# A change to a kernel

A Trainium2 kernel in Tile for eight cores. Each change is traced through the code before it is run; then its result is given, and at the end why.

## The inputs

From the reference program:

~~~python
D_MODEL = 1024
BATCH = 1
SEQ = 512
DEPTH = 1
D_POOL = D_MODEL // 2
POOL_WINDOWS = (2, 4, 8, 16)
POOL_GROUP = D_POOL // len(POOL_WINDOWS)
D_GLA_V = D_MODEL // 2
GLA_HEADS = 4
GLA_DK = (D_GLA_V // 2) // GLA_HEADS
GLA_DV = D_GLA_V // GLA_HEADS
GLA_RANK = 16
GATE_NORM = 16.0
GLA_CHUNK = 64
D_IN = D_POOL + 2 * GLA_HEADS * GLA_DK + 2 * D_GLA_V + 2 * GLA_RANK
N_EXPERTS = 32
N_GROUPS = 4
EXPERTS_PER_GROUP = N_EXPERTS // N_GROUPS
TOP_K = 2
D_FF = 512
MOE_BLOCK = 512
EPS = 1e-6
kernel_name = "hybrid_pool_gla_groupmoe_adaln_encoder"
_drawn_inputs = setup_float32
def setup_float32(seed: int = 0) -> dict:
    key = jax.random.key(0)
    ks = jax.random.split(key, 20)
    f32 = jnp.float32
    nrm = lambda k, shape, scale: jax.random.normal(k, shape, f32) * scale
    L, D = DEPTH, D_MODEL
    return {
        "x": nrm(ks[0], (BATCH, SEQ, D), 1.0),
        "c": nrm(ks[1], (BATCH, D), 1.0),
        "w_mod": nrm(ks[2], (L, D, 6 * D), 0.5 * D ** -0.5),
        "b_mod": nrm(ks[3], (L, 6 * D), 0.02),
        "w_in": nrm(ks[4], (L, D, D_IN), D ** -0.5),
        "w_pool": nrm(ks[5], (L, len(POOL_WINDOWS), POOL_GROUP, POOL_GROUP), POOL_GROUP ** -0.5),
        "pool_scale": 1.0 + nrm(ks[6], (L, D_POOL), 0.02),
        "w_gk_up": nrm(ks[7], (L, 2, GLA_RANK, GLA_HEADS * GLA_DK), GLA_RANK ** -0.5),
        "b_gk": nrm(ks[8], (L, 2, GLA_HEADS * GLA_DK), 0.1),
        "gla_norm_g": 1.0 + nrm(ks[9], (L, GLA_DV), 0.02),
        "w_out": nrm(ks[10], (L, D, D), D ** -0.5),
        "w_router": nrm(ks[11], (D, N_EXPERTS), D ** -0.5),
        "b_router": nrm(ks[12], (N_EXPERTS,), 0.01),
        "w1": nrm(ks[13], (L, N_EXPERTS, D, D_FF), D ** -0.5),
        "w3": nrm(ks[14], (L, N_EXPERTS, D, D_FF), D ** -0.5),
        "w2": nrm(ks[15], (L, N_EXPERTS, D_FF, D), D_FF ** -0.5),
        "final_g": 1.0 + nrm(ks[16], (D,), 0.02),
    }
def setup_float32(seed=0):
    import zlib
    import numpy as np
    out = dict(_drawn_inputs(seed))
    spreads = {}
    factors = {'pool_scale': 5.452, 'b_gk': 4.255, 'gla_norm_g': 4.331, 'final_g': 2.869}
    for name, (base, spread) in spreads.items():
        noise = np.random.default_rng([zlib.crc32(name.encode()), seed]).standard_normal(out[name].shape)
        drawn = base * np.exp(spread * noise) if base else spread * noise
        out[name] = __import__('jax').numpy.asarray(drawn.astype(out[name].dtype))
    for name, factor in factors.items():
        out[name] = (out[name] * factor).astype(out[name].dtype)
    return out
def setup_inputs():
    return {k: jnp.asarray(v).astype(jnp.bfloat16) for k, v in setup_float32(0).items()}
~~~

## The kernel

This version passes the check below. Parts that the changes do not touch are left out, as marked.

~~~python
import numpy as np
import concourse.bass as bass
from concourse import mybir
from concourse.kernels.custom_comms.operand import get_peer_info
from concourse.libnrt import PhysicalAddress
from concourse.replica_groups import logical_to_physical_core_id
A8 = ("core_a", "core_b", "hbm")
G8 = [list(range(8))]
bf = mybir.dt.bfloat16
f32 = mybir.dt.float32
i32 = mybir.dt.int32
u32 = mybir.dt.uint32
AF = mybir.ActivationFunctionType
OP = mybir.AluOpType
AX = mybir.AxisListType
CAP = 64
EPS = 1e-6
def input_shard_spec():
    return {
        "c": (None, A8),
        "w_mod": (None, A8, None),
        "w1": (None, A8, None, None),
        "w3": (None, A8, None, None),
        "w2": (None, A8, None, None),
    }
def _np_bf16(a):
    return np.asarray(a, dtype=np.float32).astype(mybir.dt.np(bf))
CONST = {}
def _const_table():
    cols = []
    off = 0
    def add(name, a):
        nonlocal off
        full = np.zeros((128, a.shape[1]), np.float32)
        full[: a.shape[0]] = a
        CONST[name] = (off, a.shape[1])
        cols.append(full)
        off += a.shape[1]
    p = np.arange(128)
    add("ident", np.eye(128))
    add("maskU", (p[:, None] <= p[None, :]) * 1.0)
    add("tri", ((p[:64, None] < (p[None, :] % 64)) * 1.0))
    sel = np.zeros((128, 32))
    for R in range(8):
        for i in range(16):
            sel[R * 16 + i, (R % 2) * 16 + i] = 1
    add("sel", sel)
    add("pair", ((p[:, None] % 64) == (p[None, :] % 64)) * 1.0)
    add("slots", np.tile(np.arange(1, CAP + 1)[None], (128, 1)))
    uj = np.zeros((128, 56))
    for e in range(4):
        for t in range(7):
            uj[:, e * 7 + t] = CAP * (t + 1)
            uj[:, 28 + e * 7 + t] = e
    add("uj", uj)
    add("io32", np.tile(np.arange(32)[None], (128, 1)))
    add("iog", np.tile((np.arange(32) // 8)[None], (128, 1)))
    return np.concatenate(cols, 1)
def _sel_table():
    out = np.zeros((32, 2176), np.float32)
    for v in range(4):
        for jj in range(4):
            o = (v * 4 + jj) * 128
            out[v * 8 + jj, o:o + 64] = 1
            out[v * 8 + 4 + jj, o + 64:o + 128] = 1
    out[0, 2048:2112] = 1
    out[1, 2112:2176] = 1
    return out
MCOLS = 770
def _core_table():
    out = np.zeros((8, 128, MCOLS), np.float32)
    for r in range(8):
        h, s = r // 2, r % 2
        w = (2, 4, 8, 16)[h]
        t = np.arange(256) + 256 * s
        lo = np.clip(t - w // 2, 0, 511)
        hi = np.clip(t - w // 2 + w - 1, 0, 511)
        cnt = (hi - lo + 1).astype(np.float32)
        def blk(src):
            m = ((src[:, None] >= lo[None]) & (src[:, None] <= hi[None])) / cnt[None]
            return m - (src[:, None] == t[None])
        out[r, :, 0:256] = blk(256 * s + np.arange(128))
        out[r, :, 256:512] = blk(256 * s + 128 + np.arange(128))
        out[r, :8, 512:768] = blk(256 - 8 * s + np.arange(8))
        out[r, :64, 768] = s
        out[r, 64:, 768] = 1 - s
        out[r, :64, 769] = 0
        out[r, 64:, 769] = 1
    return out.reshape(8 * 128, MCOLS)
def kernel(tc, ins, outs):
    nc = tc.nc
    V, S, P, T, SY = nc.vector, nc.scalar, nc.gpsimd, nc.tensor, nc.sync
    ctab_np = _const_table()
    NCOL = ctab_np.shape[1]
    ctab = nc.inline_tensor(_np_bf16(ctab_np), name="ctab")
    ctab2 = nc.inline_tensor(_np_bf16(_sel_table()), name="ctab2")
    mtab = nc.inline_tensor(_np_bf16(_core_table()), name="mtab")
    import contextlib
    with contextlib.ExitStack() as st:
        pp = st.enter_context(tc.psum_pool(name="ps", bufs=8))
        pool = st.enter_context(tc.sbuf_pool(name="sb", bufs=1))
        cnt = [0]
        early = contextlib.ExitStack()
        cur = [early.enter_context(tc.sbuf_pool(name="early", bufs=1))]
        MAIN = {"ct", "idf", "ones", "pairf", "epst", "wrf", "rbb", "iouf", "onesf", "wz", "x1", "fgb", "brb", "xo", "wrg", "hTf"}
        def sb(shape, dt, name):
            keep = name in MAIN or name[:3] in ("vec", "w1_", "w3_", "w2_")
            return (pool if keep else cur[0]).tile(shape, dt, name=name)
        def ps(shape=(128, 512), dt=f32):
            cnt[0] += 1
            return pp.tile(list(shape), dt, name=f"ps{cnt[0]}", tag="b")
        x = ins["x"][0]
        pid_s = SY.partition_id()
        hs = SY.snap(pid_s // 2)
        ss_ = SY.snap(pid_s % 2)
        pid_p = P.partition_id()
        hp = P.snap(pid_p // 2)
        cs = sb([128, 1], bf, "cs")
        SY.dma_start(out=cs[:], in_=ins["c"].rearrange("a b -> b a"))
        wm = sb([128, 6144], bf, "wm")
        wmod = ins["w_mod"][0]
        SY.dma_start(out=wm[:, 0:2048], in_=wmod[:, 0:2048])
        ct = sb([128, NCOL], bf, "ct")
        SY.dma_start(out=ct[:, 0:128], in_=ctab[:, 0:128])
        def C(name, rows=128):
            o, n = CONST[name]
            return ct[0:rows, o:o + n]
        xh = sb([128, 2, 1024], bf, "xh")
        for t in range(2):
            SY.dma_start(out=xh[:, t], in_=x[bass.ds(ss_ * 256 + t * 128, 128), :])
        xl = sb([8, 1024], bf, "xl")
        SY.dma_start(out=xl[:], in_=x[bass.ds(256 - ss_ * 8, 8), :])
        bm = sb([48, 128], bf, "bm")
        SY.dma_start(out=bm[:], in_=ins["b_mod"][0].rearrange("(j p) -> j p", p=128))
        win = ins["w_in"][0].rearrange("(k p) n -> p k n", p=128)
        wr_ = sb([128, 8, 32], bf, "wr_")
        SY.dma_start(out=wr_[:], in_=win[:, :, 2048:2080])
        wkk = sb([128, 8, 128], bf, "wkk")
        SY.dma_start(out=wkk[:, :, 0:64], in_=win[:, :, bass.ds(hs * 64 + 768, 64)])
        wgk = sb([32, 128], bf, "wgk")
        P.memset(wgk[:], 0.0)
        gk = ins["w_gk_up"][0]
        P.dma_start(out=wgk[0:16, 0:64], in_=gk[0][:, bass.ds(hp * 64, 64)])
        P.dma_start(out=wgk[16:32, 64:128], in_=gk[1][:, bass.ds(hp * 64, 64)])
        bgk = sb([128, 1], bf, "bgk")
        bg = ins["b_gk"][0].unsqueeze(2)
        for d_ in range(2):
            P.dma_start(out=bgk[d_ * 64:d_ * 64 + 64], in_=bg[d_][bass.ds(hp * 64, 64)])
        wqq = sb([128, 8, 128], bf, "wqq")
        SY.dma_start(out=wqq[:, :, 0:64], in_=win[:, :, bass.ds(hs * 64 + 512, 64)])
        wvu = sb([128, 8, 256], bf, "wvu")
        SY.dma_start(out=wvu[:, :, 0:128], in_=win[:, :, bass.ds(hs * 128 + 1024, 128)])
        SY.dma_start(out=wvu[:, :, 128:256], in_=win[:, :, bass.ds(hs * 128, 128)])
        SY.dma_start(out=ct[:, 128:NCOL], in_=ctab[:, 128:NCOL])
        wg = sb([128, 8, 128], bf, "wg")
        SY.dma_start(out=wg[:], in_=win[:, :, bass.ds(hs * 128 + 1536, 128)])
        mt = sb([128, MCOLS], bf, "mt")
        SY.dma_start(out=mt[:], in_=mtab[bass.ds(pid_s * 128, 128), :])
        wpl = sb([128, 128], bf, "wpl")
        SY.dma_start(out=wpl[:], in_=ins["w_pool"][0][bass.ds(hs, 1)].rearrange("a c d -> (a c) d"))
        ng = sb([128, 1], bf, "ng")
        P.dma_start(out=ng[:], in_=ins["gla_norm_g"].rearrange("a b -> b a"))
        psc = sb([128, 1], bf, "psc")
        P.dma_start(out=psc[:], in_=ins["pool_scale"].rearrange("a b -> b a")[bass.ds(hp * 128, 128)])
        for q in range(4):
            SY.dma_start(out=wm[:, 2048 + q * 1024:3072 + q * 1024], in_=wmod[:, 2048 + q * 1024:3072 + q * 1024])
        ct2 = sb([32, 2176], bf, "ct2")
        SY.dma_start(out=ct2[:], in_=ctab2[:, :])
        fgl = sb([2, 512], bf, "fgl")
        P.dma_start(out=fgl[:], in_=ins["final_g"].rearrange("(e f) -> e f", e=2))
        brt = sb([1, 32], bf, "brt")
        P.dma_start(out=brt[:], in_=ins["b_router"].rearrange("(a e) -> a e", a=1))
        wo = sb([128, 2, 1024], bf, "wo")
        for j in range(2):
            SY.dma_start(out=wo[:, j], in_=ins["w_out"][0][bass.ds(hs * 128 + j * 512, 128), :])
        xo = sb([128, 512], bf, "xo")
        xv = x.rearrange("(s t S i) (e f) -> e S t s i f", s=2, t=2, S=8, e=2)
        for dh in range(2):
            for t in range(2):
                SY.dma_start(out=xo[dh * 64 + t * 32:dh * 64 + t * 32 + 32, :],
                             in_=xv[dh][bass.ds(pid_s, 1)][:, t].rearrange("S s i f -> (S s) i f"))
        wrt = sb([128, 8, 32], bf, "wrt")
        SY.dma_start(out=wrt[:], in_=ins["w_router"].rearrange("(k p) e -> p k e", p=128))
        W1 = sb([128, 4, 8, 512], bf, "w1_")
        W3 = sb([128, 4, 8, 512], bf, "w3_")
        W2 = sb([128, 4, 4, 1024], bf, "w2_")
        w1 = [W1[:, e] for e in range(4)]
        w3 = [W3[:, e] for e in range(4)]
        w2 = [W2[:, e] for e in range(4)]
        pieces = []
        for pr in range(2):
            for e in (2 * pr, 2 * pr + 1):
                for k in range(8):
                    pieces.append((w1[e][:, k], ins["w1"][0, e][k * 128:(k + 1) * 128, :]))
                for k in range(8):
                    pieces.append((w3[e][:, k], ins["w3"][0, e][k * 128:(k + 1) * 128, :]))
            for f in range(4):
                for e in (2 * pr, 2 * pr + 1):
                    for hf in range(2):
                        cs_ = slice(hf * 512, (hf + 1) * 512)
                        pieces.append((w2[e][:, f, cs_], ins["w2"][0, e][f * 128:(f + 1) * 128, cs_]))
        def bulk(n, gate=None):
            last = None
            for _ in range(min(n, len(pieces))):
                d_, s_ = pieces.pop(0)
                if last is None:
                    if gate is not None:
                        P.tensor_copy(out=d_[0:1, 0:1], in_=gate)
                    last = SY.dma_start(out=d_, in_=s_)
                else:
                    with tc.issue_after(last.ins if hasattr(last, "ins") else last):
                        last = SY.dma_start(out=d_, in_=s_)
        idn = C("ident")
        idf = sb([128, 128], f32, "idf")
        P.tensor_copy(out=idf[:], in_=idn)
        maskU = C("maskU")
        P.tensor_copy(out=wkk[:, :, 64:128], in_=wkk[:, :, 0:64])
        P.tensor_copy(out=wqq[:, :, 64:128], in_=wqq[:, :, 0:64])
        maskL = sb([128, 128], bf, "maskL")
        P.tensor_scalar(out=maskL[:], in0=maskU, scalar1=-1.0, scalar2=1.0, op0=OP.mult, op1=OP.add)
        ones = sb([128, 128], bf, "ones")
        P.memset(ones[:], 1.0)
        epst = sb([128, 1], f32, "epst")
        P.memset(epst[:], EPS)
        pairf = sb([128, 128], f32, "pairf")
        P.tensor_copy(out=pairf[:], in_=C("pair"))
        bgf = sb([128, 2], f32, "bgf")
        P.tensor_scalar(out=bgf[:, 0:1], in0=bgk[:], scalar1=-1.0, scalar2=None, op0=OP.mult)
        ngf = sb([128, 2], f32, "ngf")
        P.tensor_scalar(out=ngf[:, 0:1], in0=ng[:], scalar1=1.0, scalar2=None, op0=OP.mult)
        P.tensor_copy(out=ngf[:, 1:2], in_=psc[:])
        mkf = sb([128, 2], f32, "mkf")
        P.tensor_copy(out=mkf[:], in_=mt[:, 768:770])
        onesf = sb([128, 256], f32, "onesf")
        P.memset(onesf[:], 1.0)
        wrf = sb([128, 8, 32], f32, "wrf")
        P.tensor_copy(out=wrf[:], in_=wrt[:])
        def inst(i):
            return i.ins if hasattr(i, "ins") else i
        def rsqrt_mean(dst, ssum, n):
            r = dst.shape[0]
            q = S.activation(out=dst, in_=ssum, func=AF.Sqrt, scale=1.0 / n, bias=epst[0:r, :])
            V.reciprocal(out=dst, in_=dst)
            return q
        iouf = sb([128, 64], f32, "iouf")
        P.tensor_copy(out=iouf[:, 0:32], in_=C("io32"))
        P.tensor_copy(out=iouf[:, 32:64], in_=C("iog"))
        wz = sb([128, 512], bf, "wz")
        V.memset(wz[:], 0.0)
        pwz = ps()
        def warm(n, src):
            for _ in range(n):
                T.matmul(pwz[:], wz[:, 0:128], src, start=True, stop=True)
        def sigmoid_exp(dst, src, tmp, scale=-1.0):
            S.activation(out=tmp, in_=src, func=AF.Exp, scale=scale)
            V.tensor_scalar(out=tmp, in0=tmp, scalar1=1.0, scalar2=None, op0=OP.add)
            V.reciprocal(out=dst, in_=tmp)
        cf = sb([128, 4], f32, "cf")
        spd = sb([128, 1], f32, "spd")
        ch = sb([128, 2], bf, "ch")
        sigmoid_exp(cf[:, 1:2], cs[:], cf[:, 0:1])
        V.tensor_tensor(out=cf[:, 2:3], in0=cf[:, 1:2], in1=cs[:], op=OP.mult)
        S.activation(out=spd[:], in_=cf[:, 0:1], func=AF.Sqrt)
        V.tensor_copy(out=ch[:, 0:1], in_=cf[:, 2:3])
        V.tensor_tensor(out=cf[:, 3:4], in0=cf[:, 2:3], in1=ch[:, 0:1], op=OP.subtract)
        V.tensor_copy(out=ch[:, 1:2], in_=cf[:, 3:4])
        modc = sb([128, 48], f32, "modc")
        def exchange(*items):
            with tc.collective(replica_groups=G8, shared_outs=[o for o, _, _ in items], sems=len(items)) as cc:
                incs = [cc.remote_dma_broadcast_einops(o, i, remote_sem=q, **kw) for (o, i, kw), q in zip(items, cc.sems)]
                for (o, _, _), q, n in zip(items, cc.sems, incs):
                    cc.wait_inc(q, n, acquire=[o])
        AG = {"repeat": "R p f -> S p R f"}
        A2A = {"rearrange": "R P S F -> S P R F"}
        def mod_part(j0, j1, nm):
            n = j1 - j0
            pm = ps([128, n, 2])
            for j in range(n):
                T.matmul(pm[:, j], wm[:, (j0 + j) * 128:(j0 + j + 1) * 128], ch[:], start=True, stop=True)
            mp = sb([128, n, 2], f32, nm + "p")
            V.tensor_copy(out=mp[:], in_=pm[:])
            mq = sb([128, n], f32, nm + "q")
            V.tensor_tensor(out=mq[:], in0=mp[:, :, 0], in1=mp[:, :, 1], op=OP.add)
            mg = sb([128, 8, n], f32, nm + "g")
            return mg, mq
        def mod_fin(j0, j1, mg, eng):
            if eng is V:
                V.tensor_reduce(out=modc[:, j0:j1], in_=mg[:].rearrange("p r j -> p j r"), axis=AX.X, op=OP.add)
                V.tensor_tensor(out=modc[:, j0:j1], in0=modc[:, j0:j1], in1=bmt[:, j0:j1], op=OP.add)
            else:
                n = j1 - j0
                eng.tensor_tensor(out=mg[:, 0:4], in0=mg[:, 0:4], in1=mg[:, 4:8], op=OP.add)
                eng.tensor_tensor(out=mg[:, 0:2], in0=mg[:, 0:2], in1=mg[:, 2:4], op=OP.add)
                eng.tensor_tensor(out=mg[:, 0], in0=mg[:, 0], in1=mg[:, 1], op=OP.add)
                eng.tensor_tensor(out=modc[:, j0:j1], in0=mg[:, 0], in1=bmt[:, j0:j1], op=OP.add)
        mga, mqa = mod_part(0, 16, "ma")
        exchange((mga[:], mqa[:], AG))
        warm(5, wm[:, 0:512])
        pbm = ps([128, 48], bf)
        T.transpose(pbm[:], bm[:], idn[0:48, 0:48])
        bmt = sb([128, 48], f32, "bmt")
        V.tensor_copy(out=bmt[:], in_=pbm[:])
        V.tensor_scalar(out=bmt[:, 8:16], in0=bmt[:, 8:16], scalar1=1.0, scalar2=None, op0=OP.add)
        V.tensor_scalar(out=bmt[:, 32:40], in0=bmt[:, 32:40], scalar1=1.0, scalar2=None, op0=OP.add)
        warm(5, xh[:, 1, 0:512])
        ssq = sb([128, 4], f32, "ssq")
        P.memset(ssq[:], 1.0)
        xn = sb([128, 2, 1024], bf, "xn")
        xnl = sb([8, 1024], bf, "xnl")
        S.activation(out=xn[:, 0], in_=xh[:, 0], func=AF.Square, accum_out=ssq[:, 0:1])
        V.scalar_tensor_tensor(out=xn[:, 1], in0=xh[:, 1], scalar=1.0, in1=xh[:, 1], op0=OP.mult, op1=OP.mult, accum_out=ssq[:, 1:2])
        S.activation(out=xnl[:], in_=xl[:], func=AF.Square, accum_out=ssq[0:8, 2:3])
        rst = sb([128, 4], f32, "rst")
        rst_q = rsqrt_mean(rst[:, 0:3], ssq[:, 0:3], 1024)
        with tc.issue_after(inst(rst_q)):
            S.activation(out=spd[:], in_=cf[:, 0:1], func=AF.Softplus)
        for t in range(2):
            V.tensor_scalar(out=xn[:, t], in0=xh[:, t], scalar1=rst[:, t:t + 1], scalar2=None, op0=OP.mult)
        V.tensor_scalar(out=xnl[:], in0=xl[:], scalar1=rst[0:8, 2:3], scalar2=None, op0=OP.mult)
        mod_fin(0, 16, mga, V)
        hT = sb([128, 8, 264], bf, "hT")
        for k in range(8):
            pt = ps([128, 264], bf)
            for t in range(2):
                T.transpose(pt[:, t * 128:(t + 1) * 128], xn[:, t, k * 128:(k + 1) * 128], idn)
            T.transpose(pt[:, 256:264], xnl[:, k * 128:(k + 1) * 128], idn[0:8, 0:8])
            if k % 2 == 0:
                V.tensor_scalar(out=hT[:, k], in0=pt[:], scalar1=modc[:, 8 + k:9 + k], scalar2=modc[:, k:k + 1], op0=OP.mult, op1=OP.add)
            else:
                S.activation(out=hT[:, k], in_=pt[:], func=AF.Identity, scale=modc[:, 8 + k:9 + k], bias=modc[:, k:k + 1])
        pr_ = ps([32, 256])
        for k in range(8):
            T.matmul(pr_[:], wr_[:, k], hT[:, k, 0:256], start=k == 0, stop=k == 7)
        rT = sb([32, 256], bf, "rT")
        V.tensor_copy(out=rT[:], in_=pr_[:])
        pre = ps([128, 256])
        T.matmul(pre[:], wgk[:], rT[:], start=True, stop=True)
        def zgrp(w, n=256):
            t_ = ps([128, n])
            for k in range(8):
                T.matmul(t_[:], w[:, k], hT[:, k, 0:n], start=k == 0, stop=k == 7)
            return t_
        pk = zgrp(wkk)
        pq = zgrp(wqq)
        vb = sb([128, 2, 128], bf, "vb")
        ub = sb([128, 2, 128], bf, "ub")
        def vu(t):
            t_ = ps([128, 256])
            for k in range(8):
                T.matmul(t_[:], hT[:, k, t * 128:(t + 1) * 128], wvu[:, k], start=k == 0, stop=k == 7)
            S.copy(out=vb[:, t], in_=t_[:, 0:128])
            V.tensor_copy(out=ub[:, t], in_=t_[:, 128:256])
        vu(0)
        L = sb([128, 256], f32, "L")
        S.activation(out=L[:], in_=pre[:], func=AF.Softplus, scale=-1.0, bias=bgf[:, 0:1])
        tanhd = sb([128, 1], f32, "tanhd")
        S.activation(out=tanhd[:], in_=L[:, 0:1], func=AF.Exp, scale=-1.0)
        E = sb([128, 256], f32, "E")
        V.tensor_tensor_scan(out=E[:], data0=onesf[:], data1=L[:], initial=0.0, op0=OP.mult, op1=OP.subtract)
        av = sb([128, 8], f32, "av")
        P.memset(av[:], 0.0)
        P.tensor_copy(out=av[0:64, 0:1], in_=E[0:64, 255:256])
        V.scalar_tensor_tensor(out=E[64:128], in0=L[64:128], scalar=-1.0, in1=E[64:128], op0=OP.mult, op1=OP.subtract)
        P.tensor_tensor(out=av[64:128, 1:2], in0=E[64:128, 255:256], in1=L[64:128, 255:256], op=OP.add)
        cen = sb([128, 4], f32, "cen")
        Ecol = E[:].rearrange("p (n i) -> p n i", n=2)[:, :, 63]
        V.tensor_scalar(out=cen[:, 0:2], in0=Ecol, scalar1=1.0 / 16, scalar2=None, op0=OP.mult)
        V.tensor_scalar(out=cen[:, 2:4], in0=Ecol, scalar1=-1.0 / 16, scalar2=None, op0=OP.mult)
        eq = sb([128, 2, 128], f32, "eq")
        ek = sb([128, 2, 128], f32, "ek")
        for n in range(2):
            S.activation(out=ek[:, n], in_=E[:, 128 * n:128 * n + 128], func=AF.Exp, scale=-1.0 / 16, bias=cen[:, n:n + 1])
        for n in range(2):
            S.activation(out=eq[:, n], in_=E[:, 128 * n:128 * n + 128], func=AF.Exp, scale=1.0 / 16, bias=cen[:, 2 + n:3 + n])
        ar = sb([128, 8], f32, "ar")
        sc16 = sb([128, 2], f32, "sc16")
        P.tensor_scalar(out=sc16[:], in0=av[:, 0:2], scalar1=1.0 / 16, scalar2=None, op0=OP.mult)
        P.tensor_scalar(out=ar[:, 0:2], in0=cen[:, 2:4], scalar1=sc16[:, 0:1], scalar2=None, op0=OP.add)
        P.tensor_scalar(out=ar[:, 2:4], in0=cen[:, 0:2], scalar1=sc16[:, 1:2], scalar2=None, op0=OP.subtract)
        P.tensor_tensor(out=ar[0:64, 4:5], in0=cen[0:64, 1:2], in1=cen[0:64, 0:1], op=OP.subtract)
        P.tensor_tensor(out=ar[64:128, 4:5], in0=cen[64:128, 0:1], in1=cen[64:128, 1:2], op=OP.subtract)
        ea = sb([128, 8], f32, "ea")
        S.activation(out=ea[:, 0:5], in_=ar[:, 0:5], func=AF.Exp)
        P.tensor_scalar(out=ea[:, 2:4], in0=ea[:, 2:4], scalar1=mkf[:, 0:1], scalar2=None, op0=OP.mult)
        P.tensor_tensor(out=ea[:, 5:6], in0=ea[:, 4:5], in1=mkf[:, 1:2], op=OP.mult)
        P.tensor_tensor(out=ea[:, 6:7], in0=ea[:, 4:5], in1=ea[:, 5:6], op=OP.subtract)
        qe = sb([128, 2, 128], bf, "qe")
        ke = sb([128, 2, 128], bf, "ke")
        V.tensor_tensor(out=ke[:], in0=pk[:].rearrange("p (n i) -> p n i", n=2), in1=ek[:], op=OP.mult)
        V.scalar_tensor_tensor(out=qe[:], in0=pq[:].rearrange("p (n i) -> p n i", n=2), scalar=0.125, in1=eq[:], op0=OP.mult, op1=OP.mult)
        pkt = ps([128, 2, 128], bf)
        for n in range(2):
            T.transpose(pkt[:, n], ke[:, n], idn)
        kt = sb([128, 2, 128], bf, "kt")
        V.tensor_copy(out=kt[:], in_=pkt[:])
        vu(1)
        pup = ps([128, 2, 128])
        for n in range(2):
            T.matmul(pup[:, n], kt[:, n], vb[:, n], start=True, stop=True)
        g0 = sb([128, 128], f32, "g0")
        gs = sb([128, 128], bf, "gs")
        V.tensor_scalar(out=g0[:], in0=pup[:, 0], scalar1=ea[:, 0:1], scalar2=None, op0=OP.mult)
        V.scalar_tensor_tensor(out=gs[:], in0=pup[:, 1], scalar=ea[:, 1:2], in1=g0[:], op0=OP.mult, op1=OP.add)
        gall = sb([128, 8, 128], bf, "gall")
        paf = ps([128, 2, 128])
        pab = ps([128, 2, 128])
        for n in range(2):
            T.matmul(paf[:, n], ke[0:64, n], qe[0:64, n], start=True, stop=True)
            T.matmul(pab[:, n], ke[64:128, n], qe[64:128, n], start=True, stop=True)
        mgb, mqb = mod_part(16, 48, "mb")
        exchange((gall[:], gs[:], AG), (mgb[:], mqb[:], AG))
        bulk(22, mqb[0:1, 0:1])
        pu = ps([8, 128])
        for k in range(8):
            T.matmul(pu[:], hT[:, k, 256:264], wvu[:, k, 128:256], start=k == 0, stop=k == 7)
        uh = sb([8, 128], bf, "uh")
        V.tensor_copy(out=uh[:], in_=pu[:])
        pg = zgrp(wg)
        Tn = sb([128, 2, 128], f32, "Tn")
        V.tensor_scalar(out=Tn[:, 0], in0=pup[:, 1], scalar1=ea[:, 5:6], scalar2=None, op0=OP.mult)
        V.tensor_scalar(out=Tn[:, 1], in0=pup[:, 0], scalar1=ea[:, 6:7], scalar2=None, op0=OP.mult)
        af_ = sb([128, 2, 128], bf, "af_")
        ab_ = sb([128, 2, 128], bf, "ab_")
        for n in range(2):
            V.tensor_tensor(out=af_[:, n], in0=paf[:, n], in1=maskU, op=OP.mult)
            V.tensor_tensor(out=ab_[:, n], in0=pab[:, n], in1=maskL[:], op=OP.mult)
        sg = sb([128, 256], f32, "sg")
        sg_i = S.activation(out=sg[:], in_=pg[:], func=AF.Sigmoid)
        with tc.issue_after(inst(sg_i)):
            spd_i = S.activation(out=spd[:], in_=cf[:, 0:1], func=AF.Sqrt)
        V.tensor_tensor(out=sg[:], in0=sg[:], in1=pg[:], op=OP.mult)
        po = ps([128, 2, 128])
        for n in range(2):
            T.matmul(po[:, n], vb[:, n], af_[:, n], start=n == 0, stop=False)
            po_a = T.matmul(po[:, n], vb[:, n], ab_[:, n], start=False, stop=False)
        pf = ps()
        T.matmul(pf[:], ct2[0:2, 2048:2176], fgl[:], start=True, stop=True)
        pxt = ps([128, 4, 128], bf)
        for jj in range(4):
            T.transpose(pxt[:, jj], xo[:, jj * 128:(jj + 1) * 128], idn)
        pbr = ps([128, 32])
        T.matmul(pbr[:], ones[0:1, :], brt[:], start=True, stop=True)
        brb = sb([128, 32], f32, "brb")
        with tc.issue_after(inst(spd_i)):
            S.copy(out=brb[:], in_=pbr[:])
        fgb = sb([128, 512], f32, "fgb")
        with tc.issue_after(inst(spd_i)):
            S.copy(out=fgb[:], in_=pf[:])
        ppl = ps([128, 256])
        T.matmul(ppl[:], ub[:, 0], mt[:, 0:256], start=True, stop=False)
        T.matmul(ppl[:], ub[:, 1], mt[:, 256:512], start=False, stop=False)
        T.matmul(ppl[:], uh[:], mt[0:8, 512:768], start=False, stop=True)
        plT = sb([128, 256], bf, "plT")
        with tc.issue_after(inst(spd_i)):
            S.copy(out=plT[:], in_=ppl[:])
        pyp = ps([128, 256])
        T.matmul(pyp[:], wpl[:], plT[:], start=True, stop=True)
        yp = sb([128, 256], f32, "yp")
        S.activation(out=yp[:], in_=pyp[:], func=AF.Identity, scale=ngf[:, 1:2])
        mod_fin(16, 48, mgb, V)
        pmt = ps([32, 128])
        T.transpose(pmt[:], modc[:, 16:48], idf[:])
        mhi = sb([32, 128], bf, "mhi")
        xoTf = sb([128, 4, 128], f32, "xoTf")
        S.copy(out=xoTf[:], in_=pxt[:])
        pid_v = V.partition_id()
        prt = V.snap((pid_v + 1) % 2 + (pid_v // 2) * 2)
        sin = sb([128, 2, 128], bf, "sin")
        gp = gall[:, bass.ds(prt, 1), :].rearrange("p a f -> p (a f)")
        for n in range(2):
            sin_i = V.scalar_tensor_tensor(out=sin[:, n], in0=gp, scalar=ea[:, 2 + n:3 + n], in1=Tn[:, n], op0=OP.mult, op1=OP.add)
        for n in range(2):
            po_i = T.matmul(po[:, n], sin[:, n], qe[:, n], start=False, stop=n == 1)
        sq = sb([128, 256], bf, "sq")
        sq_i = S.activation(out=sq[:], in_=po[:].rearrange("p n i -> p (n i)"), func=AF.Square)
        yg = sb([128, 256], bf, "yg")
        yg_i = V.scalar_tensor_tensor(out=yg[:], in0=po[:].rearrange("p n i -> p (n i)"), scalar=ngf[:, 0:1], in1=sg[:], op0=OP.mult, op1=OP.mult)
# ... lines 478 to 481 left out
        S.copy(out=rb1[:], in_=prb[:])
        with tc.issue_after(inst(sq_i)):
            S.copy(out=mhi[:], in_=pmt[:])
        pss = ps([128, 256])
# ... lines 486 to 497 left out
        pms = [[None, None], [None, None]]
        with tc.issue_after(inst(pss_i)):
            for t in range(2):
                for c_ in range(2):
# ... lines 502 to 520 left out
        def mkvec(v):
            pv = ps()
            for jj in range(4):
                o = (v * 4 + jj) * 128
                T.matmul(pv[:, jj * 128:(jj + 1) * 128], ct2[:, o:o + 128], mhi[:], start=True, stop=True)
            vt = sb([128, 512], f32, f"vec{v}")
            S.copy(out=vt[:], in_=pv[:])
            return vt
        g1b = mkvec(0)
        sc2b = mkvec(2)
# ... lines 531 to 533 left out
        P.tensor_tensor(out=wrs[:], in0=wrf[:], in1=modc[:, 32:40].unsqueeze(2).broadcast_to([128, 8, 32]), op=OP.mult)
        P.tensor_tensor(out=wrg[:], in0=wrs[:], in1=modc[:, 16:24].unsqueeze(2).broadcast_to([128, 8, 32]), op=OP.mult)
        plg = ps([128, 32])
        def logits(lhs, rhs, first):
            for c_ in range(2):
                for k in range(8):
                    i_ = T.matmul(plg[c_ * 64:(c_ + 1) * 64], lhs(k), rhs[:, k], start=first and k == 0, stop=not first and k == 7)
            return i_
        lg_i = logits(lambda k: xoTf[:, k % 4, (k // 4) * 64:(k // 4) * 64 + 64], wrs, True)
        pmx = ps()
# ... lines 544 to 571 left out
        r2_q = rsqrt_mean(r2, pt_[:], 1024)
        with tc.issue_after(inst(s1_i)):
            g2b = mkvec(3)
        zl = sb([128, 32], f32, "zl")
# ... lines 576 to 578 left out
        H = sb([128, 8, 512], bf, "H")
        jnk1 = sb([128, 2], f32, "jnk1")
        with tc.issue_after(inst(r2_q)):
            S.activation(out=jnk1[:, 1:2], in_=r2, func=AF.Sigmoid)
        with tc.issue_after(inst(plg_i)):
            warm(8, h2b[:])
        sg_ = sb([128, 32], f32, "sg_")
# ... lines 586 to 612 left out
        gpay_i = V.scalar_tensor_tensor(out=gpay[:].rearrange("p s e -> p (s e)"), in0=sg_[:], scalar=1.0, in1=oh[:], op0=OP.mult, op1=OP.mult, accum_out=gsu[:, 0:1])
        gpay_i = gpay_i.ins if hasattr(gpay_i, "ins") else gpay_i
        GR = sb([128, 8, 4], f32, "GR")
        exchange((H[:], h2b[:], AG), (GR[:], gpay[:], A2A))
# ... lines 617 to 620 left out
        A = sb([128, 8, 4], bf, "A")
# ... lines 622 to 627 left out
        for R in range(8):
            ptt_i = T.matmul(ptt[:], ones[0:64, :], A[0:64, R], start=R == 0, stop=R == 7)
        with tc.issue_after(inst(ptt_i)):
            warm(2, h2b[:])
        rk = sb([128, 8, 4], f32, "rk")
# ... lines 633 to 636 left out
        NJ = 28
# ... lines 638 to 640 left out
        def unit_list():
            F = sb([128, NJ], f32, "F")
            V.tensor_tensor(out=F[:].rearrange("p (e t) -> p e t", t=7), in0=ne[:].unsqueeze(2).broadcast_to([128, 4, 7]),
                            in1=uj[:, 0:NJ].rearrange("p (e t) -> p e t", t=7), op=OP.is_gt)
            Fs = sb([128, NJ], f32, "Fs")
            V.tensor_tensor_scan(out=Fs[:], data0=onesf[:, 0:NJ], data1=F[:], initial=0.0, op0=OP.mult, op1=OP.add)
            nui = sb([128, 1], i32, "nui")
            V.tensor_scalar(out=nui[:], in0=Fs[:, NJ - 1:NJ], scalar1=1.0, scalar2=None, op0=OP.max)
            return F, Fs, nui
        def unit_place(F, Fs, cn, sfx):
            su = late.tile([128, 3, NJ], f32, name="su" + sfx)
            V.scalar_tensor_tensor(out=su[:, 0], in0=Fs[:], scalar=cn, in1=F[:], op0=OP.is_equal, op1=OP.mult)
            V.tensor_tensor(out=su[:, 1:3], in0=su[:, 0].unsqueeze(1).broadcast_to([128, 2, NJ]), in1=uj.rearrange("p (a j) -> p a j", a=2), op=OP.mult)
            bs = late.tile([128, 2], f32, name="bs" + sfx)
            V.tensor_reduce(out=bs[:], in_=su[:, 1:3], axis=AX.X, op=OP.add)
            eu_i = late.tile([128, 1], i32, name="eu_i" + sfx)
            V.tensor_copy(out=eu_i[:], in_=bs[:, 1:2])
            selE = late.tile([128, 4], f32, name="selE" + sfx)
            V.tensor_reduce(out=selE[:], in_=su[:, 0].rearrange("p (e t) -> p e t", t=7), axis=AX.X, op=OP.add)
            tU = late.tile([128, 2, 8, 4], f32, name="tU" + sfx)
# ... lines 661 to 663 left out
            rU = late.tile([128, 2, 8], f32, name="rU" + sfx)
            V.tensor_reduce(out=rU[:], in_=tU[:], axis=AX.X, op=OP.add)
            V.tensor_scalar(out=rU[:, 0], in0=rU[:, 0], scalar1=bs[:, 0:1], scalar2=None, op0=OP.subtract)
            PmU = late.tile([128, 8, CAP], bf, name="PmU" + sfx)
            V.tensor_tensor(out=PmU[:], in0=C("slots").unsqueeze(1).broadcast_to([128, 8, CAP]),
                            in1=rU[:, 0].unsqueeze(2).broadcast_to([128, 8, CAP]), op=OP.is_equal)
            PgU = late.tile([64, 8, CAP], bf, name="PgU" + sfx)
            P.tensor_tensor(out=PgU[:], in0=PmU[0:64], in1=rU[0:64, 1].unsqueeze(2).broadcast_to([64, 8, CAP]), op=OP.mult)
            return PmU, PgU, eu_i
        def unit_gather(PmU, sfx):
            XU = late.tile([128, 8, CAP], bf, name="XU" + sfx)
            pux = [ps([128, 4, CAP]) for _ in range(2)]
            for jj in range(4):
                for R in range(8):
                    for dh in range(2):
                        q = slice(dh * 64, dh * 64 + 64)
                        T.matmul(pux[dh][:, jj], H[q, R, jj * 128:(jj + 1) * 128], PmU[q, R], start=R == 0, stop=R == 7)
            S.copy(out=XU[:, 0:4], in_=pux[0][:])
            V.tensor_copy(out=XU[:, 4:8], in_=pux[1][:])
            return XU
        def unit_expert(eu_i):
            return nc.values_load(eu_i[0:1, 0:1], engines=[mybir.EngineType.PE], min_val=0, max_val=3)
        def unit_up(XU, eu, sfx):
            pus = []
            for W in (W1, W3):
                pu_ = ps([64, 512])
                for k in range(8):
                    T.matmul(pu_[:], XU[:, k], W[:, bass.ds(eu, 1), k].rearrange("p a c -> p (a c)"), start=k == 0, stop=k == 7)
                pus.append(pu_)
            hsU = late.tile([64, 512], f32, name="hsU" + sfx)
            S.activation(out=hsU[:], in_=pus[0][:], func=AF.Silu)
            hdU = late.tile([64, 512], bf, name="hdU" + sfx)
            V.tensor_tensor(out=hdU[:], in0=pus[1][:], in1=hsU[:], op=OP.mult)
            return hdU
        def unit_down(eu, hdU, PgU, sfx, hT=None):
            if hT is None:
# ... lines 700 to 702 left out
                hTU = late.tile([128, 4, CAP], bf, name="hTU" + sfx)
                V.tensor_copy(out=hTU[:], in_=phu[:])
            else:
                hTU = hT[:, :, 0:64]
            pcu = ps([64, 8, CAP], bf)
            for R in range(8):
                T.transpose(pcu[:, R], PgU[:, R], idn[0:64, 0:64])
            if sfx == "a":
                CTU, YU = CTUz, YUz
            else:
                CTU = late.tile([64, 8, CAP], bf, name="CTU" + sfx)
                YU = late.tile([64, 1024], bf, name="YU" + sfx)
            S.copy(out=CTU[0:64], in_=pcu[:])
            for c_ in range(2):
                pyu = ps([64, 512])
                for f in range(4):
                    T.matmul(pyu[:], hTU[:, f], W2[:, bass.ds(eu, 1), f, c_ * 512:(c_ + 1) * 512].rearrange("p a c -> p (a c)"), start=f == 0, stop=f == 3)
                if c_ == 0:
                    S.copy(out=YU[0:64, 0:512], in_=pyu[:])
                else:
                    V.tensor_copy(out=YU[0:64, 512:1024], in_=pyu[:])
            return CTU, YU
        slots = C("slots")
        Pm = late.tile([128, 8, 4, CAP], bf, name="Pm", tag="Pm")
        Pg = late.tile([128, 8, 4, CAP], bf, name="Pg", tag="Pg")
        XT = late.tile([128, 8, 4, CAP], bf, name="XT", tag="XT")
# ... lines 729 to 737 left out
        for pr in range(2):
            ec = slice(pr * 128, pr * 128 + 128)
            for dh in range(2):
                for j2 in range(2):
                    o_ = XTv[:, dh * 4 + j2 * 2:dh * 4 + j2 * 2 + 2, ec]
                    if j2 == 0:
                        xt_last = V.tensor_copy(out=o_, in_=pgx[dh][j2][:, :, ec])
                    else:
                        S.copy(out=o_, in_=pgx[dh][j2][:, :, ec])
        CTUz = late.tile([128, 8, CAP], bf, name="CTUz", tag="CTUz")
        YUz = late.tile([128, 1024], bf, name="YUz", tag="YUz")
        P.memset(CTUz[64:128], 0.0)
        P.memset(YUz[64:128], 0.0)
        for R in range(8):
            Pg_i = P.tensor_tensor(out=Pg[0:64, R], in0=Pm[0:64, R], in1=GR[0:64, R].unsqueeze(2).broadcast_to([64, 4, CAP]), op=OP.mult)
        with tc.issue_after(inst(Pg_i)):
            P.memset(accx[:], 0.0)
        cn = sb([128, 1], f32, "cn")
        P.memset(cn[:], 1.0)
        with tc.issue_after(xt_last.ins if hasattr(xt_last, "ins") else xt_last):
            F, Fs, nui = unit_list()
            PmU, PgU, eu_i = unit_place(F, Fs, cn[:], "a")
        def ffn13(e):
            p1 = ps([128, 4, CAP])
            p3 = ps([128, 4, CAP])
            for wz_, pz in ((w1[e], p1), (w3[e], p3)):
                for f in range(4):
                    for k in range(8):
                        T.matmul(pz[:, f], wz_[:, k, f * 128:(f + 1) * 128], XT[:, k, e], start=k == 0, stop=k == 7)
            hs_ = late.tile([128, 4, CAP], f32, name=f"hs{e}", tag="hs", bufs=2)
            S.activation(out=hs_[:], in_=p1[:], func=AF.Silu)
            hd = late.tile([128, 4, CAP], bf, name=f"hd{e}", tag="hd", bufs=4)
            V.tensor_tensor(out=hd[:], in0=p3[:], in1=hs_[:], op=OP.mult)
            return hd
        Y = late.tile([128, 2, 1024], bf, name="Y", tag="Y")
        def ffn2(pr, hids):
            for c_ in range(2):
                py = ps()
                for f in range(4):
                    for q in range(2):
                        T.matmul(py[q * 64:q * 64 + 64], hids[q][:, f], w2[2 * pr + q][:, f, c_ * 512:(c_ + 1) * 512], start=f == 0, stop=f == 3)
                if c_ == 0:
                    S.copy(out=Y[:, pr, 0:512], in_=py[:])
                else:
                    V.tensor_copy(out=Y[:, pr, 512:1024], in_=py[:])
        def pair_up(XU, eu):
            pus = []
            for W in (W1, W3):
                pu_ = ps()
                for k in range(8):
                    T.matmul(pu_[0:64], XU[:, k], W[:, bass.ds(eu, 1), k].rearrange("p a c -> p (a c)"), start=k == 0, stop=k == 7)
                    T.matmul(pu_[64:128], XT[:, k, 3], W[:, 3, k], start=k == 0, stop=k == 7)
                pus.append(pu_)
            hsU = late.tile([128, 512], f32, name="hsP")
            hdU = late.tile([128, 512], bf, name="hdP")
            S.activation(out=hsU[:], in_=pus[0][:], func=AF.Silu)
            V.tensor_tensor(out=hdU[:], in0=pus[1][:], in1=hsU[:], op=OP.mult)
            return hdU
        def pair_hT(hdU):
            phu = ps([128, 4, 128], bf)
            for f in range(4):
                T.transpose(phu[:, f], hdU[:, f * 128:(f + 1) * 128], idn)
            hTP = late.tile([128, 4, 128], bf, name="hTP")
            V.tensor_copy(out=hTP[:], in_=phu[:])
            return hTP
        h0 = ffn13(0)
        h1 = ffn13(1)
        h2_ = ffn13(2)
        XU = unit_gather(PmU, "a")
# ... lines 807 to 810 left out
        CT = late.tile([128, 2, 8, 64], bf, name="CT", tag="CT")
# ... lines 812 to 817 left out
        with tc.If(npr > 1):
            with tc.For_i(1, npr, 1):
                V.tensor_scalar(out=cn[:], in0=cn[:], scalar1=1.0, scalar2=None, op0=OP.add)
                PmL, PgL, euL = unit_place(F, Fs, cn[:], "b")
                XL = unit_gather(PmL, "b")
                euR = unit_expert(euL)
                hdL = unit_up(XL, euR, "b")
                CL, YL = unit_down(euR, hdL, PgL, "b")
# ... lines 826 to 830 left out
        CTU, YU = unit_down(eu, None, PgU, "a", hTP)
# ... lines 832 to 872 left out
        V.tensor_copy(out=fall[:, 0], in_=fo[:])
        with tc.collective(replica_groups=G8, shared_outs=[fall[:, 1:8]], sems=1) as cc:
            (recv,) = cc.sems
            for arm in tc.SwitchCoreId([mybir.EngineType.Pool], n=128):
                r = int(arm.logical) % 8
                base = int(arm.logical) - r
                def peer(src, dst):
                    a_ = PhysicalAddress.from_phys(logical_to_physical_core_id(src), node_id=arm.pa.node_id)
                    b_ = PhysicalAddress.from_phys(logical_to_physical_core_id(dst), node_id=arm.pa.node_id)
                    return get_peer_info(a_, b_)
                if r:
                    to = peer(base + r, base)
                    cc.remote_dma(fall[:, r], fo[:], remote_sem=recv, pid=to.peer_pid, routing_id=to.peer_routing_id, dma_engine_mask=to.peer_dma_mask)
                else:
                    cc.wait_entry_barrier(synchronizes=[fall[:, 1:8]])
                    total = sum(bin(peer(base + q, base).peer_dma_mask).count("1") for q in range(1, 8))
                    cc.wait_inc(recv, total, acquire=[fall[:, 1:8]])
        ov = outs[0][0].rearrange("(s t S i) (e f) -> e t s i S f", s=2, t=2, S=8, e=2)
        for dh in range(2):
            for t in range(2):
                for s_ in range(2):
                    o = dh * 64 + t * 32 + s_ * 16
                    (SY if s_ else S).dma_start(out=ov[dh, t, s_], in_=fall[o:o + 16])
~~~

## The check

Each version is built for the chip and then run in the instruction-level simulator with its race detector on. The run must end, and the outputs must be finite and agree with the reference within bounds. A version can fail by a data race, a semaphore race, a deadlock, NaN or inf, wrong values, a read of memory that it has not written, or a refusal by the build. The simulator fills memory that was never written with NaN and refuses most reads of bytes that still belong to an earlier tile. Tile gives a tile its slot at its first write; tiles of one tag take their slots in the order in which the code first writes them, while other ready work may be reordered; a deadlock over slots is found when the kernel is built.

## Change 1, to the kernel above

~~~diff
--- before.py
+++ after.py
@@ -140,12 +140,8 @@
         wgk = sb([32, 128], bf, "wgk")
         P.memset(wgk[:], 0.0)
         gk = ins["w_gk_up"][0]
-        P.dma_start(out=wgk[0:16, 0:64], in_=gk[0][:, bass.ds(hp * 64, 64)])
-        P.dma_start(out=wgk[16:32, 64:128], in_=gk[1][:, bass.ds(hp * 64, 64)])
         bgk = sb([128, 1], bf, "bgk")
         bg = ins["b_gk"][0].unsqueeze(2)
-        for d_ in range(2):
-            P.dma_start(out=bgk[d_ * 64:d_ * 64 + 64], in_=bg[d_][bass.ds(hp * 64, 64)])
         wqq = sb([128, 8, 128], bf, "wqq")
         SY.dma_start(out=wqq[:, :, 0:64], in_=win[:, :, bass.ds(hs * 64 + 512, 64)])
         wvu = sb([128, 8, 256], bf, "wvu")
@@ -159,17 +155,13 @@
         wpl = sb([128, 128], bf, "wpl")
         SY.dma_start(out=wpl[:], in_=ins["w_pool"][0][bass.ds(hs, 1)].rearrange("a c d -> (a c) d"))
         ng = sb([128, 1], bf, "ng")
-        P.dma_start(out=ng[:], in_=ins["gla_norm_g"].rearrange("a b -> b a"))
         psc = sb([128, 1], bf, "psc")
-        P.dma_start(out=psc[:], in_=ins["pool_scale"].rearrange("a b -> b a")[bass.ds(hp * 128, 128)])
         for q in range(4):
             SY.dma_start(out=wm[:, 2048 + q * 1024:3072 + q * 1024], in_=wmod[:, 2048 + q * 1024:3072 + q * 1024])
         ct2 = sb([32, 2176], bf, "ct2")
         SY.dma_start(out=ct2[:], in_=ctab2[:, :])
         fgl = sb([2, 512], bf, "fgl")
-        P.dma_start(out=fgl[:], in_=ins["final_g"].rearrange("(e f) -> e f", e=2))
         brt = sb([1, 32], bf, "brt")
-        P.dma_start(out=brt[:], in_=ins["b_router"].rearrange("(a e) -> a e", a=1))
         wo = sb([128, 2, 1024], bf, "wo")
         for j in range(2):
             SY.dma_start(out=wo[:, j], in_=ins["w_out"][0][bass.ds(hs * 128 + j * 512, 128), :])
@@ -251,6 +243,8 @@
         def warm(n, src):
             for _ in range(n):
                 T.matmul(pwz[:], wz[:, 0:128], src, start=True, stop=True)
+        ssq = sb([128, 4], f32, "ssq")
+        ssq_i = P.memset(ssq[:], 1.0)
         def sigmoid_exp(dst, src, tmp, scale=-1.0):
             S.activation(out=tmp, in_=src, func=AF.Exp, scale=scale)
             V.tensor_scalar(out=tmp, in0=tmp, scalar1=1.0, scalar2=None, op0=OP.add)
@@ -295,6 +289,15 @@
                 eng.tensor_tensor(out=modc[:, j0:j1], in0=mg[:, 0], in1=bmt[:, j0:j1], op=OP.add)
         mga, mqa = mod_part(0, 16, "ma")
         exchange((mga[:], mqa[:], AG))
+        with tc.issue_after(inst(ssq_i)):
+            P.dma_start(out=wgk[0:16, 0:64], in_=gk[0][:, bass.ds(hp * 64, 64)])
+            P.dma_start(out=wgk[16:32, 64:128], in_=gk[1][:, bass.ds(hp * 64, 64)])
+            for d_ in range(2):
+                P.dma_start(out=bgk[d_ * 64:d_ * 64 + 64], in_=bg[d_][bass.ds(hp * 64, 64)])
+            P.dma_start(out=ng[:], in_=ins["gla_norm_g"].rearrange("a b -> b a"))
+            P.dma_start(out=psc[:], in_=ins["pool_scale"].rearrange("a b -> b a")[bass.ds(hp * 128, 128)])
+            P.dma_start(out=fgl[:], in_=ins["final_g"].rearrange("(e f) -> e f", e=2))
+            P.dma_start(out=brt[:], in_=ins["b_router"].rearrange("(a e) -> a e", a=1))
         warm(5, wm[:, 0:512])
         pbm = ps([128, 48], bf)
         T.transpose(pbm[:], bm[:], idn[0:48, 0:48])
@@ -303,8 +306,6 @@
         V.tensor_scalar(out=bmt[:, 8:16], in0=bmt[:, 8:16], scalar1=1.0, scalar2=None, op0=OP.add)
         V.tensor_scalar(out=bmt[:, 32:40], in0=bmt[:, 32:40], scalar1=1.0, scalar2=None, op0=OP.add)
         warm(5, xh[:, 1, 0:512])
-        ssq = sb([128, 4], f32, "ssq")
-        P.memset(ssq[:], 1.0)
         xn = sb([128, 2, 1024], bf, "xn")
         xnl = sb([8, 1024], bf, "xnl")
         S.activation(out=xn[:, 0], in_=xh[:, 0], func=AF.Square, accum_out=ssq[:, 0:1])
~~~

### Trace

1. The diff, hunk by hunk.
   - Hunk 1 removes the two `P.dma_start` into `wgk` (after its `P.memset`) and the two into `bgk`. The `sb(...)` calls for `wgk` [32,128] and `bgk` [128,1] stay.
   - Hunk 2 removes the loads of `ng` [128,1], `psc` [128,1], `fgl` [2,512] and `brt` [1,32]. Their `sb(...)` calls stay.
   - Hunk 3 puts `ssq = sb([128, 4], f32, "ssq")` and `ssq_i = P.memset(ssq[:], 1.0)` after `warm`, before `sigmoid_exp`.
   - Hunk 4 puts all eight loads after `exchange((mga[:], mqa[:], AG))`, under `tc.issue_after(inst(ssq_i))`.
   - Hunk 5 removes the old `ssq` lines.
   No PSUM bank, pool tag, shape or explicit semaphore changes.

2. Hunk 1, `wgk`. Is the zero fill still ordered before the loads? `P.memset(wgk[:], 0.0)` stays at the top. The moved loads write `wgk[0:16, 0:64]` and `wgk[16:32, 64:128]` later in the code, so the overlap is a write after a write that Tile tracks. The reader is `T.matmul(pre[:], wgk[:], rT[:], start=True, stop=True)`, far below the exchange and after `pr_` and `rT`. The program order is memset, two loads, matmul, and the unloaded corners hold zeros. `wgk` closes at that matmul line.

3. Hunk 1, `bgk`. The writes now stand after the first exchange: for `d_` = 0, `bgk[0:64]` from `bg[0][hp*64 ...]`, and for `d_` = 1, `bgk[64:128]` from `bg[1]`. Together they cover all 128 partitions. Who reads `bgk`? The printed line is `P.tensor_scalar(out=bgf[:, 0:1], in0=bgk[:], scalar1=-1.0, scalar2=None, op0=OP.mult)`. It stands between the `pairf` copy and the `ngf` tile, above `onesf`, `wrf`, `inst`, `rsqrt_mean`, `iouf`, `wz` and `warm`. The diff touches none of those lines: hunk 3 begins with `warm` as context, which is already below the `bgf` line.
   So the code order is now `bgk = sb(...)`, the `bgf` read of `bgk[:]`, `ssq` memset, `cf` chain, `mod_part(0, 16, "ma")`, the exchange, then the `bgk` loads.

4. Is there any other writer of `bgk` before that read? The allocation is `sb([128, 1], bf, "bgk")`, which goes to `cur[0].tile(...)` in the `early` pool and writes nothing. The only writes are the two moved loads. The read at `bgf` is thus the first access to the tile, with 128 partitions of 2 bytes that no instruction has filled.

5. Could scheduling put the loads before the read? Dependencies come from the access history in the order of the code. When the read is traced, there is no earlier write for it to depend on. When the loads are traced afterwards, they find the read already there, so they are ordered after it as writes after a read. Ready work may be reordered, but not across that edge. The `issue_after(inst(ssq_i))` edge also puts the loads behind a Pool memset that is itself below the `bgf` line, so it pulls no load upward. The read comes first on every schedule.

6. Hunk 2, `ng` and `psc`. The same question applies. The readers are `P.tensor_scalar(out=ngf[:, 0:1], in0=ng[:], scalar1=1.0, scalar2=None, op0=OP.mult)` and `P.tensor_copy(out=ngf[:, 1:2], in_=psc[:])`. Both stand directly after the `bgf` line, above hunk 3. The loads of `ng` and `psc` are now below the exchange. So two more tiles are read before their only write, and the result of step 3 holds for them too.

7. Hunk 2, `fgl` and `brt`. The readers are `T.matmul(pf[:], ct2[0:2, 2048:2176], fgl[:], ...)` and `T.matmul(pbr[:], ones[0:1, :], brt[:], ...)`. Both come after the second exchange in the code, well below hunk 4. The loads precede them, so Tile orders the matmuls behind the loads. These two are sound.

8. Hunk 3, `ssq`. Does the earlier memset change who fills the tile? The readers and partial writers remain `S.activation(... accum_out=ssq[:, 0:1])`, the `V.scalar_tensor_tensor(... accum_out=ssq[:, 1:2])`, the third into `ssq[0:8, 2:3]`, then `rsqrt_mean(rst[:, 0:3], ssq[:, 0:3], 1024)`. All are below. The memset writes all four columns first, and partitions 8 to 127 of column 2 keep 1.0. Nothing prints a second `sb(..., "ssq")`, since hunk 5 removes it, so the name is made once. The 16 bytes per partition are unchanged in size, and no space is added.

9. Hunk 4, legality and names. `inst` is defined above its use, and `ssq_i` is returned by `P.memset`. The DMAs are issued from Pool, those of `wgk`, `bgk` and `psc` with the offset `hp`, a Pool snap, as before. The Trainium skill's DMA page names the GpSimd queue as the software descriptor path, which plain copies may use. Every source and destination is bf16, so no cast occurs. The destinations are SBUF and the sources HBM. Could the exchange's wait on Pool block the loads into a cycle? The first exchange sends `mqa`, made from `wm` and `ch`, whose loads are on `SY`, and waits for other cores' broadcasts. None of that needs a moved load. The edge goes only from the `ssq` memset, which waits on nothing here. No cycle shows from these lines.

10. What follows from the early reads? The `bgf`, `ngf[:, 0:1]` and `ngf[:, 1:2]` instructions are real Pool instructions that read SBUF bytes which hold nothing from their own tile. Tile gives a tile its slot at its first write, and here the first write is traced after the read. So either the read is refused as one of an unwritten tile, or it takes the NaN fill. If the run continued, `bgf[:, 0:1]` would be the bias of `S.activation(out=L[:], in_=pre[:], func=AF.Softplus, scale=-1.0, bias=bgf[:, 0:1])`, and NaN would spread through `L`, `E`, `ek` and `eq`. The loads that arrive later fill `bgk` but never refresh `bgf`, because no second `bgf` or `ngf` write is printed. The read of unwritten memory comes before any such NaN.

11. Left-out lines (478 to 481 and later ranges) lie below every line used here. None can write `bgk`, `ng` or `psc` before the `bgf` line, since all printed code from the `sb` calls to that line is complete.

12. Weighing. The certain fault is the read of `bgk`, then `ng` and `psc`, before any write, fixed by code order on every schedule. The moves of `wgk`, `fgl`, `brt` and `ssq` are sound. A NaN downstream is only a later symptom, and a builder refusal over the unslotted tile is a less likely form of the same fault. The forecast is a read of memory that was never written, at the `bgf` line.

Verdict before the run: it reads memory that it has not written, or goes out of bounds (chance of passing: 3 in 100).

### Result

The version read memory that it had not written, or went out of bounds.

~~~text
concourse.bass_interp.WorkerFailure: Worker process crashed during simulation: 1 (exit code 1), 2 (exit code 1), 3 (exit code 1), 4 (exit code 1), 5 (exit code 1), 6 (exit code 1), 7 (exit code 1), 8 (exit code 1)
Worker 1 raised RuntimeError: Attempt to read data for sbuf tensor bgk_126 (id: 15) accessed memory that's uninitialized
(The other workers' errors are in this exception's `raised`, and on stderr.)
~~~

## Trying a fix

Steps 3 to 6 of the trace already found this fault. The message names `bgk_126`, the `bgk` tile that the `bgf` line reads ahead of its loads; `ng` and `psc` have the same slip. The repair has to trace all three Pool reads behind the moved loads, which keeps the loads deferred.

~~~diff
--- before.py
+++ after.py
@@ -218,8 +218,5 @@
         P.tensor_copy(out=pairf[:], in_=C("pair"))
         bgf = sb([128, 2], f32, "bgf")
-        P.tensor_scalar(out=bgf[:, 0:1], in0=bgk[:], scalar1=-1.0, scalar2=None, op0=OP.mult)
         ngf = sb([128, 2], f32, "ngf")
-        P.tensor_scalar(out=ngf[:, 0:1], in0=ng[:], scalar1=1.0, scalar2=None, op0=OP.mult)
-        P.tensor_copy(out=ngf[:, 1:2], in_=psc[:])
         mkf = sb([128, 2], f32, "mkf")
         P.tensor_copy(out=mkf[:], in_=mt[:, 768:770])
@@ -299,4 +296,7 @@
             P.dma_start(out=fgl[:], in_=ins["final_g"].rearrange("(e f) -> e f", e=2))
             P.dma_start(out=brt[:], in_=ins["b_router"].rearrange("(a e) -> a e", a=1))
+        P.tensor_scalar(out=bgf[:, 0:1], in0=bgk[:], scalar1=-1.0, scalar2=None, op0=OP.mult)
+        P.tensor_scalar(out=ngf[:, 0:1], in0=ng[:], scalar1=1.0, scalar2=None, op0=OP.mult)
+        P.tensor_copy(out=ngf[:, 1:2], in_=psc[:])
         warm(5, wm[:, 0:512])
         pbm = ps([128, 48], bf)
~~~

Each of `bgk`, `ng` and `psc` is now written by its loads before the Pool instruction that reads it is traced, so Tile makes the read wait. The readers of `bgf` and `ngf` stand further down, at the Softplus, `yp` and `yg`. Tile sizes and exchange counts stay the same. What remains is a second fault hidden by the first, perhaps around Pool's loads behind the exchange; none shows in the printed lines. Chance of passing: 93 in 100.

The patched version passed the check.

The run confirms that, with the three Pool reads behind the moved loads, the eight cores finish with outputs within bounds; the patched version was not run on a chip. The patch cures the fault and keeps all eight loads below the first exchange. It gives up no part of the change: the three small conversions only stand lower, behind the loads that they needed before too. The code shows no further place to mend.

## Why change 1 failed

The rule that decides the case is that Tile builds its dependencies from the accesses in the order of the code, so a read written above its load never waits for it. Before the change the loads stood above these reads, and that order alone protected them.

A chip would be harmed too. By the code, `bgf` and `ngf` would be computed from whatever SBUF held, and the later loads never refresh them. That is not run.

The trace in hindsight. The forecast was right, and steps 3 to 5 decided it. The result settles the doubt of steps 10 and 12 about the form: the program was built, and the simulator stopped at the uninitialized read, before any NaN could spread. Step 6 rightly adds `ng` and `psc`, which the printed message does not name; the patched version traces their reads behind their loads as well. Step 9 speaks of the exchange's wait on Pool, which is false of the wait for the other cores' broadcasts: `cc.wait_inc(q, n, acquire=[o])`, written without `block_collective=True`, only declares a count and itself holds no engine, and this core's later accesses to the acquired buffer wait for it. Its conclusion that no cycle arises stands. Step 11 named the left-out lines and rested nothing on them.

To carry over. When a load is moved down in a Tile kernel, find every reader of its tile, small conversion copies included, and check that each still stands below the load in the code. An `issue_after` edge placed on the load does not move an earlier-written reader behind it.
